# Split-precision (F32R hi/lo) sum-of-squares matmul for the ffn0, mix1 and ffn1 norms

A Trainium2 kernel in raw Bass, reviewed for correctness before it was run.

## The reference

~~~python
import math
import jax, jax.numpy as jnp
from jax import lax
import numpy as np
D_MODEL = 1024
BATCH = 1
SEQ = 512
DEPTH = 2
N_MEM = 256
NORM_EPS = 1e-6
ROPE_THETA = 500000.0
HEAD_DIM = 64
ROT_DIM = HEAD_DIM // 4
BLOCK = 128
LRU_WIDTH = D_MODEL
LRU_HEADS = 4
LRU_HEAD_DIM = LRU_WIDTH // LRU_HEADS
CONV_WIDTH = 4
LRU_C = 8.0
B_HEADS = 8
B_WIDTH = B_HEADS * HEAD_DIM
DILATED_PATTERN = ((128, 1), (512, 4), (2048, 16))
C_HEADS = 16
C_KV_HEADS = 2
C_WINDOW = 128
C_Q_WIDTH = C_HEADS * HEAD_DIM
C_KV_WIDTH = C_KV_HEADS * HEAD_DIM
C_QKV = C_Q_WIDTH + 2 * C_KV_WIDTH
XA_HEADS = 4
XA_HEAD_DIM = 128
XA_WIDTH = XA_HEADS * XA_HEAD_DIM
D_FF = -(-8 * D_MODEL // (3 * 256)) * 256
AB_IN = 2 * LRU_WIDTH + 3 * B_WIDTH
AB_SPLITS = (LRU_WIDTH, 2 * LRU_WIDTH, 2 * LRU_WIDTH + B_WIDTH, 2 * LRU_WIDTH + 2 * B_WIDTH)
AB_OUT = LRU_WIDTH + B_WIDTH
N_EVEN = (DEPTH + 1) // 2
N_ODD = DEPTH // 2
NEG = -1e30
kernel_name = "hybrid_rglru_dilated_swa_sink_block"
def rms_norm(x, g):
    xf = x.astype(jnp.float32)
    xf = xf * lax.rsqrt(jnp.mean(xf * xf, axis=-1, keepdims=True) + NORM_EPS)
    return (xf * g.astype(jnp.float32)).astype(x.dtype)
def rope_tables(L):
    inv = ROPE_THETA ** (-jnp.arange(0, ROT_DIM, 2, dtype=jnp.float32) / ROT_DIM)
    ang = jnp.arange(L, dtype=jnp.float32)[:, None] * inv[None, :]
    return jnp.cos(ang), jnp.sin(ang)
def partial_rope(x, cos, sin):
    half = ROT_DIM // 2
    cos = cos.astype(x.dtype)
    sin = sin.astype(x.dtype)
    x1 = x[..., :half]
    x2 = x[..., half:ROT_DIM]
    return jnp.concatenate([x1 * cos - x2 * sin, x2 * cos + x1 * sin, x[..., ROT_DIM:]], axis=-1)
def banded_attention(q, k, v, max_dist, sinks=None):
    Bsz, Hq, L, hd = q.shape
    Hkv = k.shape[1]
    G = Hq // Hkv
    nb = -(-L // BLOCK)
    Lp = nb * BLOCK
    pad = ((0, 0), (0, 0), (0, Lp - L), (0, 0))
    qb = jnp.pad(q, pad).reshape(Bsz, Hkv, G, nb, BLOCK, hd)
    kb = jnp.pad(k, pad).reshape(Bsz, Hkv, nb, BLOCK, hd)
    vb = jnp.pad(v, pad).reshape(Bsz, Hkv, nb, BLOCK, hd)
    def band(t):
        prev = jnp.pad(t, ((0, 0), (0, 0), (1, 0), (0, 0), (0, 0)))[:, :, :nb]
        return jnp.concatenate([prev, t], axis=3)
    kband, vband = band(kb), band(vb)
    s = jnp.einsum('bhgnqd,bhnkd->bhgnqk', qb, kband).astype(jnp.float32) * (hd ** -0.5)
    blk = jnp.arange(nb)[:, None, None]
    qpos = blk * BLOCK + jnp.arange(BLOCK)[None, :, None]
    kpos = (blk - 1) * BLOCK + jnp.arange(2 * BLOCK)[None, None, :]
    dist = qpos - kpos
    mask = (dist >= 0) & (dist <= max_dist) & (kpos >= 0)
    s = jnp.where(mask, s, NEG)
    m = jnp.max(s, axis=-1, keepdims=True)
    if sinks is not None:
        sk = sinks.astype(jnp.float32).reshape(1, Hkv, G, 1, 1, 1)
        m = jnp.maximum(m, sk)
        e = jnp.exp(s - m)
        den = jnp.sum(e, axis=-1, keepdims=True) + jnp.exp(sk - m)
    else:
        e = jnp.exp(s - m)
        den = jnp.sum(e, axis=-1, keepdims=True)
    p = e / den
    lse = (m + jnp.log(den))[..., 0]
    o = jnp.einsum('bhgnqk,bhnkd->bhgnqd', p.astype(v.dtype), vband)
    o = o.reshape(Bsz, Hq, Lp, hd)[:, :, :L]
    lse = lse.reshape(Bsz, Hq, Lp)[:, :, :L]
    return o, lse
def dilated_attention(q, k, v):
    Bsz, H, L, hd = q.shape
    outs, lses = [], []
    for window, d in DILATED_PATTERN:
        Ld = L // d
        def to_strided(t):
            return t.reshape(Bsz, H, Ld, d, hd).transpose(0, 1, 3, 2, 4).reshape(Bsz, H * d, Ld, hd)
        o, lse = banded_attention(to_strided(q), to_strided(k), to_strided(v), window // d)
        outs.append(o.reshape(Bsz, H, d, Ld, hd).transpose(0, 1, 3, 2, 4).reshape(Bsz, H, L, hd))
        lses.append(lse.reshape(Bsz, H, d, Ld).transpose(0, 1, 3, 2).reshape(Bsz, H, L))
    w = jax.nn.softmax(jnp.stack(lses, axis=0), axis=0)
    o = jnp.sum(w[..., None] * jnp.stack(outs, axis=0).astype(jnp.float32), axis=0)
    return o.astype(q.dtype)
def causal_depthwise_conv(x, w, b):
    L = x.shape[1]
    xp = jnp.pad(x, ((0, 0), (CONV_WIDTH - 1, 0), (0, 0)))
    y = b + xp[:, 0:L] * w[0]
    for tap in range(1, CONV_WIDTH):
        y = y + xp[:, tap:tap + L] * w[tap]
    return y
def block_diag_linear(x, w, b):
    Bsz, L, _ = x.shape
    xh = x.reshape(Bsz, L, LRU_HEADS, LRU_HEAD_DIM)
    y = jnp.einsum('blhi,hij->blhj', xh, w) + b
    return y.reshape(Bsz, L, LRU_WIDTH)
def rg_lru(x, wa, ba, wx, bx, lam):
    r = jax.nn.sigmoid(block_diag_linear(x, wa, ba).astype(jnp.float32))
    i = jax.nn.sigmoid(block_diag_linear(x, wx, bx).astype(jnp.float32))
    log_a = -LRU_C * r * jax.nn.softplus(-lam.astype(jnp.float32))
    a = jnp.exp(log_a)
    u = jnp.sqrt(-jnp.expm1(2.0 * log_a)) * (i * x.astype(jnp.float32))
    def combine(left, right):
        a1, b1 = left
        a2, b2 = right
        return a1 * a2, a2 * b1 + b2
    _, h = lax.associative_scan(combine, (a, u), axis=1)
    return h.astype(x.dtype)
def lru_dilated_mixer(h, cos, sin, w_in, conv_w, conv_b, wa, ba, wx, bx, lam, w_out):
    Bsz, L, _ = h.shape
    proj = h @ w_in
    x_br, y_br, q, k, v = jnp.split(proj, list(AB_SPLITS), axis=-1)
    rec = rg_lru(causal_depthwise_conv(x_br, conv_w, conv_b), wa, ba, wx, bx, lam) * jax.nn.gelu(y_br)
    def heads(t):
        return t.reshape(Bsz, L, B_HEADS, HEAD_DIM).transpose(0, 2, 1, 3)
    q = partial_rope(heads(q), cos, sin)
    k = partial_rope(heads(k), cos, sin)
    att = dilated_attention(q, k, heads(v)).transpose(0, 2, 1, 3).reshape(Bsz, L, B_WIDTH)
    return jnp.concatenate([rec, att], axis=-1) @ w_out
def swa_sink_mixer(h, cos, sin, w_qkv, b_qkv, sinks, w_out, b_out):
    Bsz, L, _ = h.shape
    proj = h @ w_qkv + b_qkv
    q, k, v = jnp.split(proj, [C_Q_WIDTH, C_Q_WIDTH + C_KV_WIDTH], axis=-1)
    q = partial_rope(q.reshape(Bsz, L, C_HEADS, HEAD_DIM).transpose(0, 2, 1, 3), cos, sin)
    k = partial_rope(k.reshape(Bsz, L, C_KV_HEADS, HEAD_DIM).transpose(0, 2, 1, 3), cos, sin)
    v = v.reshape(Bsz, L, C_KV_HEADS, HEAD_DIM).transpose(0, 2, 1, 3)
    o, _ = banded_attention(q, k, v, C_WINDOW - 1, sinks)
    return o.transpose(0, 2, 1, 3).reshape(Bsz, L, C_Q_WIDTH) @ w_out + b_out
def memory_cross_attention(h, mem_n, wq, wkv, wo):
    Bsz, L, _ = h.shape
    M = mem_n.shape[1]
    q = (h @ wq).reshape(Bsz, L, XA_HEADS, XA_HEAD_DIM)
    k, v = jnp.split(mem_n @ wkv, 2, axis=-1)
    k = k.reshape(Bsz, M, XA_HEADS, XA_HEAD_DIM)
    v = v.reshape(Bsz, M, XA_HEADS, XA_HEAD_DIM)
    s = jnp.einsum('blhd,bmhd->bhlm', q, k).astype(jnp.float32) * (XA_HEAD_DIM ** -0.5)
    p = jax.nn.softmax(s, axis=-1)
    o = jnp.einsum('bhlm,bmhd->blhd', p.astype(v.dtype), v).reshape(Bsz, L, XA_WIDTH)
    return o @ wo
def swiglu(h, w_gate_up, w_down):
    gate, up = jnp.split(h @ w_gate_up, 2, axis=-1)
    return (jax.nn.silu(gate) * up) @ w_down
def setup_inputs(seed: int = 0) -> dict:
    key = jax.random.key(seed)
    ks = jax.random.split(key, 32)
    f32 = jnp.float32
    def nrm(k, shape, fan_in):
        return jax.random.normal(k, shape, f32) * (fan_in ** -0.5)
    def gain(k, shape):
        return 1.0 + 0.02 * jax.random.normal(k, shape, f32)
    def small(k, shape):
        return 0.01 * jax.random.normal(k, shape, f32)
    a_c = jax.random.uniform(ks[8], (N_EVEN, LRU_WIDTH), f32, 0.9, 0.999)
    a0 = a_c ** (1.0 / LRU_C)
    lru_lambda = jnp.log(a0) - jnp.log1p(-a0)
    return {
        "x": jax.random.normal(ks[0], (BATCH, SEQ, D_MODEL), f32),
        "mem": jax.random.normal(ks[1], (BATCH, N_MEM, D_MODEL), f32),
        "mix_norm": gain(ks[2], (DEPTH, D_MODEL)),
        "ab_w_in": nrm(ks[3], (N_EVEN, D_MODEL, AB_IN), D_MODEL),
        "lru_conv_w": nrm(ks[4], (N_EVEN, CONV_WIDTH, LRU_WIDTH), CONV_WIDTH),
        "lru_conv_b": small(ks[5], (N_EVEN, LRU_WIDTH)),
        "lru_wa": nrm(ks[6], (N_EVEN, LRU_HEADS, LRU_HEAD_DIM, LRU_HEAD_DIM), LRU_HEAD_DIM),
        "lru_ba": small(ks[7], (N_EVEN, LRU_HEADS, LRU_HEAD_DIM)),
        "lru_wx": nrm(ks[9], (N_EVEN, LRU_HEADS, LRU_HEAD_DIM, LRU_HEAD_DIM), LRU_HEAD_DIM),
        "lru_bx": small(ks[10], (N_EVEN, LRU_HEADS, LRU_HEAD_DIM)),
        "lru_lambda": lru_lambda,
        "ab_w_out": nrm(ks[11], (N_EVEN, AB_OUT, D_MODEL), AB_OUT),
        "c_w_qkv": nrm(ks[12], (N_ODD, D_MODEL, C_QKV), D_MODEL),
        "c_b_qkv": small(ks[13], (N_ODD, C_QKV)),
        "c_sinks": 0.5 * jax.random.normal(ks[14], (N_ODD, C_HEADS), f32),
        "c_w_out": nrm(ks[15], (N_ODD, C_Q_WIDTH, D_MODEL), C_Q_WIDTH),
        "c_b_out": small(ks[16], (N_ODD, D_MODEL)),
        "xa_norm": gain(ks[17], (DEPTH, D_MODEL)),
        "xa_mem_norm": gain(ks[18], (DEPTH, D_MODEL)),
        "xa_wq": nrm(ks[19], (DEPTH, D_MODEL, XA_WIDTH), D_MODEL),
        "xa_wkv": nrm(ks[20], (DEPTH, D_MODEL, 2 * XA_WIDTH), D_MODEL),
        "xa_wo": nrm(ks[21], (DEPTH, XA_WIDTH, D_MODEL), XA_WIDTH),
        "ffn_norm": gain(ks[22], (DEPTH, D_MODEL)),
        "ffn_w_gate_up": nrm(ks[23], (DEPTH, D_MODEL, 2 * D_FF), D_MODEL),
        "ffn_w_down": nrm(ks[24], (DEPTH, D_FF, D_MODEL), D_FF),
        "final_norm": gain(ks[25], (D_MODEL,)),
    }
def reference(x, mem, mix_norm, ab_w_in, lru_conv_w, lru_conv_b, lru_wa, lru_ba, lru_wx, lru_bx,
              lru_lambda, ab_w_out, c_w_qkv, c_b_qkv, c_sinks, c_w_out, c_b_out, xa_norm,
              xa_mem_norm, xa_wq, xa_wkv, xa_wo, ffn_norm, ffn_w_gate_up, ffn_w_down, final_norm):
    cos, sin = rope_tables(x.shape[1])
    h = x
    for layer in range(DEPTH):
        j = layer // 2
        hn = rms_norm(h, mix_norm[layer])
        if layer % 2 == 0:
            h = h + lru_dilated_mixer(hn, cos, sin, ab_w_in[j], lru_conv_w[j], lru_conv_b[j],
                                      lru_wa[j], lru_ba[j], lru_wx[j], lru_bx[j], lru_lambda[j],
                                      ab_w_out[j])
        else:
            h = h + swa_sink_mixer(hn, cos, sin, c_w_qkv[j], c_b_qkv[j], c_sinks[j],
                                   c_w_out[j], c_b_out[j])
        h = h + memory_cross_attention(rms_norm(h, xa_norm[layer]), rms_norm(mem, xa_mem_norm[layer]),
                                       xa_wq[layer], xa_wkv[layer], xa_wo[layer])
        h = h + swiglu(rms_norm(h, ffn_norm[layer]), ffn_w_gate_up[layer], ffn_w_down[layer])
    return rms_norm(h, final_norm)
_drawn_inputs = setup_inputs
def setup_inputs(seed=0):
    import zlib
    import numpy as np
    out = dict(_drawn_inputs(seed))
    spreads = {}
    factors = {'mix_norm': 4.425,
     'lru_ba': 8.0,
     'lru_bx': 8.0,
     'c_b_qkv': 6.196,
     'c_sinks': 24.403,
     'c_b_out': 18.15,
     'xa_norm': 8.0,
     'xa_mem_norm': 8.0,
     'ffn_norm': 2.81,
     'final_norm': 7.865}
    for name, (base, spread) in spreads.items():
        noise = np.random.default_rng([zlib.crc32(name.encode()), seed]).standard_normal(out[name].shape)
        drawn = base * np.exp(spread * noise) if base else spread * noise
        out[name] = __import__('jax').numpy.asarray(drawn.astype(out[name].dtype))
    for name, factor in factors.items():
        out[name] = (out[name] * factor).astype(out[name].dtype)
    return out
~~~

## The kernel before

This version passed the check below.

Parts that the change does not touch are left out, as marked.

~~~python
import concourse.bass as bass
from concourse import mybir
from contextlib import ExitStack
F32 = mybir.dt.float32
F32R = mybir.dt.float32r
ALU = mybir.AluOpType
ACT = mybir.ActivationFunctionType
AX = mybir.AxisListType
P = 128
T = 512
D = 1024
DB = D // P
TB = T // P
M = 256
MB = M // P
LRU_HEADS = 4
B_HEADS = 8
C_HEADS = 16
HD = 64
XH = 4
D_FF = 2816
EPS = 1e-6
LRU_C = 8.0
CONV = 4
NEG = -1e30
BANK = 512
SLOTS = 4
CHUNK = (12, 10)
STAGES = [("in_x", 2, 4), ("in_q", 1, 4), ("gates", 4, 1), ("in_k", 1, 4),
# ... lines 30 to 32 left out
        STAGES += [("qkv_q0", 1, 4), ("qkv_kv", 1, 2), ("window", 2, 4), ("out1", 2, 4)]
    STAGES += [(f"xq{_l}", 1, 4), (f"xattn{_l}", 2, 2), (f"xo{_l}", 2, 2),
               (f"up{_l}0", CHUNK[0] // 2, 4), (f"down{_l}0", 2, CHUNK[0] // 2),
               (f"up{_l}1", CHUNK[1] // 2, 4), (f"down{_l}1", 2, CHUNK[1] // 2)]
GROUP0, UNIT0, GROUPS = {}, {}, {}
_g = _u = 0
for _n, _ng, _nu in STAGES:
    GROUP0[_n], UNIT0[_n], GROUPS[_n] = _g, _u, _ng
    _g += _ng
    _u += _ng * _nu
UNITS = _u
LAST_BY_TOKEN = 3
OUT0_ROWS = (4, 0, 1, 2, 3, 5)
STEPS, Y_UNITS = 12, 8
PAIRS, Q_UNITS = C_HEADS // 2, 4
PACKS = ((0, 1, 2, 8), (3, 4, 5), (6, 7))
PACK0 = 64
SPREAD1 = (PACK0 + 176, PACK0 + 48, 32)
ROT = HD // 4
NORMS = ("mix0", "xa0", "ffn0", "mix1", "xa1", "ffn1")
NORM = {n: i for i, n in enumerate(NORMS)}
COL = {}
_c = 0
for _n, _w in [(f"g_{n}", DB) for n in NORMS] + [("g_mem0", DB), ("g_mem1", DB), ("conv_w", CONV * DB), ("conv_b", DB),
                                                ("ba", DB), ("bx", DB), ("lam", DB), ("b_qkv", 10), ("b_out", DB),
                                                ("sinks", C_HEADS), ("eps", 1)]:
    COL[_n] = _c
    _c += _w
NCOL = _c
FIRST_TURN = {2: 2, 4: 3, 6: 4, 7: 5}
WARM = 18
QUARTERS = 4
def split_turns(second, end):
    if end - second == 2:
        return {-1: end, 2: end + 1, 3: end + 2, 5: end + 3, 7: end + 4, DB: end + 6}
    return {-1: second + 3, 0: min(second + 4, end + 2), 1: min(second + 5, end + 2), 2: min(second + 6, end + 2),
            3: end + 2, 5: end + 3, 7: end + 4, DB: end + 6}
def xattn_plan():
    return dict(scores=[(i, 0, M, M * i) for i in range(TB)], reduces=[(0, TB, M)], probs=[(M * i, M) for i in range(TB)],
                turns=[(M * i + P * j, BANK * j + P * i) for j in range(MB) for i in range(TB)],
                t_width=MB * BANK, values=[(j, BANK * j, 0, T, j == 0) for j in range(MB)], width=TB * M)
def window_plan():
    chunks = ((0, 1), (2, 3))
# ... lines 76 to 78 left out
    blocks = [[(i, j, start[i] + P * (j - first[i])) for i in c for j in range(first[i], i + 1)] for c in chunks]
    return dict(chunks=chunks, first=first, wide=wide, start=start, base=[start[c[0]] for c in chunks], blocks=blocks,
                c_wide=[P * len(b) for b in blocks], width=sum(wide))
def mixer_plan():
    chunks = ((0, 1), (2,), (3,))
    start = [P * i * (i + 1) // 2 for i in range(TB)]
    blocks = [[(i, j, start[i] + P * j) for i in c for j in range(i + 1)] for c in chunks]
    return dict(chunks=chunks, start=start, base=[start[c[0]] for c in chunks], blocks=blocks,
                c_wide=[P * len(b) for b in blocks], width=10 * P)
def trunk(nc, x, mem, w_in, w_gates, w_out0, w_qkv, w_out1, xa_wq, xa_wkv, xa_wo, w_gate_up, w_down,
          vectors, gains, mask0, mask1, rope_cos, rope_sin, identity, out):
    ctx = ExitStack()
    with ctx:
        base = 16512
        top = [base]
        def at(name, shape, dt, offset):
            return nc.alloc_sbuf_tensor_at(name, shape, dt, offset=offset)
        def zone(nbytes):
            top[0] += nbytes
            return top[0] - nbytes
        z_h = zone(4 * DB * T)
        z_zh, z_zl = zone(4 * DB * T), zone(4 * DB * T)
# ... lines 101 to 135 left out
        rope0 = [at(f"rope0_{i}", [P, T], F32, z_fh + 2048 * (8 + i)) for i in range(2)]
        pack0 = [at(f"pack0_{i}", [P, T], F32, o) for i, o in enumerate((z_fh + 2048 * 11, z_fl + 2048 * 8))]
        m0 = at("m0", [P, TB * P], F32, z_fl + 2048 * 11)
        v0 = at("v0", [P, TB, 512], F32, z_v)
# ... lines 140 to 146 left out
        y_in = at("y_in", [P, 2, T], F32, z_mv)
        gain = at("gain", [P, D], F32, z_x + 8192)
        row_sq = at("row_sq", [P, 2 * TB, BANK], F32, z_zh)
        y_out = at("y_out", [P, TB, D], F32, z_zl)
        sq = at("sq", [P, 2, T], F32, z_const)
        acc = at("acc", [P, T], F32, z_const + 4096)
        rstd = at("rstd", [P, T], F32, z_const + 6144)
        ident = at("ident", [P, P], F32, z_const + 8192)
        ones = at("ones", [P, P], F32, z_const + 8704)
        vec = at("vec", [P, NCOL], F32, z_const + 9216)
        z_small = z_const + 9216 + (4 * NCOL + 31) // 32 * 32
        small = at("small", [P, 8 * 8], F32, z_small)
        neg_sinks = at("neg_sinks", [P, C_HEADS], F32, z_small + 32)
        root = at("root", [P, 1], F32, z_small + 4640)
        stat = at("stat", [P, 3, 6, TB], F32, z_small + 256)
        cos_t = at("cos_t", [P, T], F32, z_small + 544)
        sin_t = at("sin_t", [P, T], F32, z_small + 2592)
        rms_tok = at("rms_tok", [P, 2 * TB], F32, z_small + 4672)
        stat0 = at("stat0", [P, 3, 5, 2 * TB], F32, z_small + 4704)
        mem_rstd = at("mem_rstd", [P, M], F32, z_small + 5184)
        rms_q = at("rms_q", [P, 2 * TB], F32, z_small + 6208)
        assert z_small + 6240 <= nc.sbuf_usable_end, (z_small + 6240, nc.sbuf_usable_end)
        ps = ctx.enter_context(nc.psum_tensor("ps", [P, 8, BANK], F32))
        flat = ps[:, :, :].rearrange("p b n -> p (b n)")
        def bank(group, m):
            return (group % 2) * 4 + m
        def sem(name):
            return ctx.enter_context(nc.semaphore(name))
        def v(name, m=0, n=1):
            return vec[:, COL[name] + m:COL[name] + m + n]
        s_ident, s_vec, s_rope, s_mask = [sem(n) for n in ("s_ident", "s_vec", "s_rope", "s_mask")]
        s_x = [sem(f"s_x_quarter{i}") for i in range(QUARTERS)]
        s_mem = sem("s_mem")
        s_raw = [sem(f"s_raw{i}") for i in range(SLOTS)]
        s_begun = sem("s_weight_begun")
        s_hi = sem("s_weight_hi")
        s_lo = sem("s_weight_lo")
        s_used = sem("s_weight_used")
        s_free = [sem("s_banks_free0"), sem("s_banks_free1")]
        s_done = {n: sem(f"s_done_{n}") for n, _, _ in STAGES if n[:2] not in ("up", "do") and "attn" not in n and n not in ("mixer", "window")}
        s_done |= {n: sem(f"s_done_{n}") for n in ("down00", "down01", "down10")}
        s_ff = sem("s_ff_tiles")
        s_ff_gate, s_ff_silu, s_ff_up = sem("s_ff_gate"), sem("s_ff_silu"), sem("s_ff_up")
        s_ff_prod, s_ff_hi, s_ff_lo = sem("s_ff_prod"), sem("s_ff_hi"), sem("s_ff_lo")
        s_h = sem("s_h")
        s_sq = sem("s_sq")
        s_acc = sem("s_acc")
        s_zh = sem("s_z_hi")
        s_zl = sem("s_z_lo")
        s_sum = sem("s_sum")
        s_rms = sem("s_rms")
        s_tok_sum, s_tok_rms, s_tok = sem("s_token_sum"), sem("s_token_rms"), sem("s_token_rstd")
        s_qk = sem("s_qk_scaled")
        s_rstd = sem("s_rstd")
        s_dve, s_act = sem("s_dve_chain"), sem("s_act_chain")
        s_const = sem("s_const")
        s_xp, s_c0, s_xc = sem("s_x_scaled"), sem("s_conv_first"), sem("s_conv")
        s_xch, s_xcl = sem("s_conv_hi"), sem("s_conv_lo")
        s_y_done, s_y, s_yg = sem("s_y_done"), sem("s_y_scaled"), sem("s_gelu")
        s_sp_e, s_sp = sem("s_exp_lambda"), sem("s_softplus")
        s_gate, s_gx = sem("s_gate_i"), sem("s_gated_input")
        s_at, s_lq, s_ls = sem("s_decay"), sem("s_one_minus_a2"), sem("s_input_scale")
        s_rec, s_rech, s_recl = sem("s_rec"), sem("s_rec_hi"), sem("s_rec_lo")
        s_v0 = sem("s_v0")
        s_qkv1, s_qkv1b, s_q1_done = sem("s_qkv1"), sem("s_qkv1_biased"), sem("s_q1_done")
        s_pack, s_spread = [sem(f"s_pack{i}") for i in range(3)], [sem(f"s_spread{i}") for i in range(3)]
        s_rot = sem("s_packs_rotated")
        s_v1p, s_v1 = sem("s_v1_turned"), sem("s_v1")
        s_ms, s_mem_sum = sem("s_mem_rms"), sem("s_mem_sum")
# ... lines 216 to 221 left out
        ATTN = {}
        for name in ("xattn0", "xattn1"):
# ... lines 224 to 228 left out
            homes = [z_turned, z_turned + 8 * a["t_width"], z_x]
            a["prob_th"] = [at(f"prob_th_{name}{i}", [P, a["t_width"]], F32R, o) for i, o in enumerate(homes)]
            a["prob_tl"] = [at(f"prob_tl_{name}{i}", [P, a["t_width"]], F32R, o + 4 * a["t_width"]) for i, o in enumerate(homes)]
            assert z_turned + 16 * a["t_width"] <= z_raw
            for s in ("scores", "max", "read", "exp", "rden", "prob", "turned", "pt", "head", "o_hi", "o_lo",
# ... lines 234 to 489 left out
        def _(pe):
# ... lines 491 to 497 left out
            def group(g_static, g, u0_static, u0, units, rhs, done, n=T, before=None, hook=None, first=0, last=None,
                      attention_told=False, only=False, hook_at=None):
                for j in range(first, units if last is None else last):
# ... lines 501 to 507 left out
                    half = (u0_static + j) % SLOTS
                    for x_, (m, kk) in enumerate(order):
                        k = 2 * j + kk
                        if before and m == 0:
# ... lines 512 to 519 left out
            def stage(name, units, rhs, done, ready=None, norm=None, first=0):
                g0, u0, ng = GROUP0[name], UNIT0[name], GROUPS[name]
                hook = (lambda: (memory_sum if norm == "mem" else norm_sum)(norm, g0 + 1)) if norm else None
                group(g0, g0, u0, u0, units, rhs, done, before=ready, hook=hook, first=first, only=ng == 1,
                      hook_at={"mix0": (3, 2), "mem": (3, 4)}.get(norm))
                if norm == "mem":
                    pe.wait_ge(s_ms, 7)
                elif norm and ng > 1:
                    pe.wait_ge(s_rms, NORM[norm] + 1)
                if norm == "mix0":
                    pe.wait_ge(s_tok_rms, 1)
                rest, at_g, at_u = ng - 1, g0 + 1, u0 + units
                def body(i):
                    for s in range(2):
                        group(at_g + s, at_g + s + 2 * i, at_u + units * s, at_u + units * s + 2 * units * i,
                              units, rhs, done)
                if 2 * units % SLOTS == 0:
                    if rest // 2:
                        loop(pe, rest // 2, body)
                    if rest % 2:
                        group(at_g + rest - 1, at_g + rest - 1, at_u + units * (rest - 1),
                              at_u + units * (rest - 1), units, rhs, done)
                else:
                    for s in range(rest):
                        group(at_g + s, at_g + s, at_u + units * s, at_u + units * s, units, rhs, done)
            def ahead(name, units, rhs, done, ready, told=True):
                g0, u0 = GROUP0[name], UNIT0[name]
                return lambda j: group(g0, g0, u0, u0, units, rhs, done, before=ready, first=j, last=j + 1,
                                       attention_told=told)
            def norm_sum(norm, g):
                pe.wait_ge(s_acc, NORM[norm] + 1)
                if g >= 2:
                    pe.wait_ge(s_free[g % 2], free_needed(g))
                if norm == "mix0":
                    for t in range(TB):
                        ins = pe.matmul(ps[:, bank(g, 2), t:t + 1], acc[:, t * P:(t + 1) * P], ones[:, 0:1],
                                        start=True, stop=True)
                    ins.then_inc(s_tok_sum, 1)
                if norm[:2] == "xa":
                    for t in range(TB):
                        ins = pe.matmul(ps[:, bank(g, 3), t:t + 1], acc[:, t * P:(t + 1) * P], ones[:, 0:1],
                                        start=True, stop=True)
                    ins.then_inc(s_sum, 1)
                    return
                pe.matmul(ps[:, bank(g, 3), :], ones[:], acc[:], start=True, stop=True).then_inc(s_sum, 1)
            def memory_sum(norm, g):
                pe.wait_ge(s_ms, 5)
                pe.wait_ge(s_free[g % 2], free_needed(g))
                pe.matmul(ps[:, bank(g, 2), 0:M], ones[:], mem_rstd[:], start=True, stop=True)
                for t in range(MB):
                    ins = pe.matmul(ps[:, bank(g, 3), t:t + 1], mem_rstd[:, t * P:(t + 1) * P], ones[:, 0:1],
                                    start=True, stop=True)
                ins.then_inc(s_mem_sum, 1)
            def z(k):
                return z_hi[:, k, :], z_lo[:, k, :]
            def f(k):
                return f_hi[:, k, :], f_lo[:, k, :]
            def z_ready(norm):
                return lambda k: pe.wait_ge(s_zl, NORM[norm] * DB + k + 1)
            def attention(a, l, fill, next_unit):
                g = GROUP0[a["name"]]
                pe.wait_ge(s_free[g % 2], free_needed(g))
                def scores(n):
                    if n == 0:
                        pe.wait_ge(s_xl, 8 * l + 2)
# ... lines 585 to 588 left out
                    for i, k0_, nk, c in a["scores"]:
                        o = flat[:, b0 + c:b0 + c + nk]
                        qh, ql = qx_hi[:, n, i * P:(i + 1) * P], qx_lo[:, n, i * P:(i + 1) * P]
                        kh, kl = mk_hi[:, n, k0_:k0_ + nk], mk_lo[:, n, k0_:k0_ + nk]
                        ins = pe.matmul(o, qh, kh, start=True, stop=False)
                        if n == 0 and i == 0:
                            ins.then_inc(s_used, 1)
                        pe.matmul(o, qh, kl, start=False, stop=False)
                        ins = pe.matmul(o, ql, kh, start=False, stop=True)
                    ins.then_inc(a["s_scores"], 1)
                def turns(n):
# ... lines 600 to 658 left out
            def memory_values(l, j, tiles=range(MB)):
# ... lines 660 to 663 left out
                for t in tiles:
# ... lines 665 to 673 left out
                    if j == 3:
                        ins.then_inc(a["s_filler"], 1)
            pe.wait_ge(s_const, 1)
            def warm(count):
                for _ in range(count):
# ... lines 679 to 788 left out
            for l in (0, 1):
                if l:
                    stage("qkv_q0", 4, z, s_done["qkv_q0"], ready=z_ready("mix1"), norm="mix1")
                    pe.wait_ge(s_rms, NORM["mix1"] + 1)
                    g, u0 = GROUP0["qkv_kv"], UNIT0["qkv_kv"]
                    pe.wait_ge(s_free[g % 2], free_needed(g))
# ... lines 795 to 987 left out
        def _(dve):
# ... lines 989 to 991 left out
            def low_part(u, u_static):
                slot = u_static % SLOTS
                dve.wait_ge(s_hi, u + 1)
                dve.tensor_tensor(w_lo[:, slot], raw[:, slot], w_hi[:, slot].bitcast(F32), ALU.subtract).then_inc(s_lo, 1)
            def low_to(u1):
                for u in range(told[0], min(u1, UNITS)):
                    low_part(u, u)
                told[0] = max(told[0], min(u1, UNITS))
            def residual(norm, done, bias=None, group0=0, norm_next=True, units=()):
                turn = split_turns(*units) if done else {}
                def low(m):
                    dve.wait_ge(s_zh, NORM[norm] * DB + m + 1)
                    dve.scalar_tensor_tensor(z_lo[:, m, :], h[:, m, :], v(f"g_{norm}", m), z_hi[:, m, :].bitcast(F32),
                                             ALU.mult, ALU.subtract).then_inc(s_zl, 1)
                    dve.wait_ge(s_sq, NORM[norm] * DB + m + 1)
                    if m == 0:
                        ins = dve.tensor_copy(acc[:], sq[:, 0, :])
                    else:
                        ins = dve.tensor_tensor(acc[:], acc[:], sq[:, m % 2, :], ALU.add)
                    if m == DB - 1:
                        ins.then_inc(s_acc, 1)
                    else:
                        link(ins)
                if done:
                    low_to(turn[-1])
                for m in range(DB if done else 0):
                    dve.wait_ge(done, m + 1)
                    b = bank(group0 + m // 4, m % 4)
                    if bias:
                        ins = dve.scalar_tensor_tensor(h[:, m, :], ps[:, b, :], v(bias, m), h[:, m, :], ALU.add, ALU.add)
                    else:
                        ins = dve.tensor_tensor(h[:, m, :], ps[:, b, :], h[:, m, :], ALU.add)
                    link(ins)
                    dve.nop().then_inc(s_free[b // 4], 1)
                    if norm_next:
                        dve.nop().then_inc(s_h, 1)
                        if m:
                            low(m - 1)
                    low_to(turn.get(m, 0))
                if norm_next:
                    for m in range(DB - 1 if done else 0, DB):
                        low(m)
                        if not done:
                            low_to(FIRST_TURN.get(m, 0))
                if done:
                    low_to(turn[DB])
            def one_over_rms(norm):
                dve.wait_ge(s_rms, NORM[norm] + 1)
                if norm[:2] == "xa":
                    link(dve.reciprocal(rms_q[:, TB:], rms_q[:, TB:]))
                    dve.tensor_scalar(rms_q[:, 0:TB], rms_q[:, TB:], P ** -0.5, None, ALU.mult).then_inc(s_rstd, 1)
                else:
                    dve.reciprocal(rstd[:], sq[:, 0, :]).then_inc(s_rstd, 1)
                dve.wait_ge(s_rstd, NORM[norm] + 1)
            def scaled(dst, g, m, done, count, free=1):
                dve.wait_ge(done, count)
                b = bank(g, m)
                link(dve.tensor_tensor(dst, ps[:, b, :], rstd[:], ALU.mult))
                dve.nop().then_inc(s_free[b // 4], free)
            def rotate(rows, tmp, tiles):
                r = slice(0, 32 * tiles)
                swap = list(range(8, 16)) + list(range(8)) + list(range(24, 32)) + list(range(16, 24))
                link(dve.stream_shuffle(tmp[0][r, :], rows[r, :], swap))
                dve.tensor_tensor(tmp[1][r, :], rows[r, :], cos_t[r, :], ALU.mult)
                link(dve.tensor_tensor(tmp[0][r, :], tmp[0][r, :], sin_t[r, :], ALU.mult))
                dve.tensor_tensor(rows[r, :], tmp[1][r, :], tmp[0][r, :], ALU.add).then_inc(s_rot, 1)
            def memory_squares():
                dve.wait_ge(s_ms, 4)
# ... lines 1060 to 1066 left out
            def memory_low(l, tiles=range(DB)):
                for m in tiles:
                    dve.wait_ge(s_mh, DB * l + m + 1)
                    dve.scalar_tensor_tensor(mem_lo[l][:, m, :], (mem_x0, mem_x1)[l][:, m, :], v(f"g_mem{l}", m),
                                             mem_hi[l][:, m, :].bitcast(F32), ALU.mult, ALU.subtract).then_inc(s_ml, 1)
            def keys_scaled(a):
                for n in range(XH):
# ... lines 1074 to 1076 left out
            def keys_low(l):
                for b in range(2):
                    dve.wait_ge(s_xh, 8 * l + b + 1)
                    dve.tensor_tensor(mk_lo[:, 2 * b:2 * b + 2, :], mk[:, 2 * b:2 * b + 2, :],
                                      mk_hi[:, 2 * b:2 * b + 2, :].bitcast(F32), ALU.subtract).then_inc(s_xl, 1)
            def values_low(a, l, t):
                dve.wait_ge(s_xh, 8 * l + 6 + t + 1)
                dve.scalar_tensor_tensor(mv_lo[:, t, :], ps[:, a["o_banks"][t], :], small[:, t:t + 1],
                                         mv_hi[:, t, :].bitcast(F32), ALU.mult, ALU.subtract).then_inc(s_xl, 1)
            def query_low(l, t):
                g = GROUP0[f"xq{l}"]
                dve.wait_ge(s_xh, 8 * l + 2 + t + 1)
                dve.tensor_tensor(qx_lo[:, t, :], ps[:, bank(g, t), :], qx_hi[:, t, :].bitcast(F32), ALU.subtract).then_inc(s_xl, 1)
            def output(a, tile, k):
                dve.wait_ge(a["s_o_hi"], tile + 1)
                dve.tensor_tensor(f_lo[:, k, :], ps[:, a["o_banks"][tile % 2], :], f_hi[:, k, :].bitcast(F32),
                                  ALU.subtract).then_inc(a["s_o_lo"], 1)
            def attention(a, l):
                u0 = UNIT0[a["name"]]
                def maxima(n):
# ... lines 1097 to 1100 left out
                    link(dve.tensor_reduce(st[:, 0, 0:TB], flat[:, s0 + c:s0 + c + k * w].rearrange("p (k w) -> p k w", w=w),
                                           AX.X, ALU.max, negate=True))
                    dve.tensor_tensor(st[:, 1, 0:TB], st[:, 0, 0:TB], rms_q[:, 0:TB], ALU.mult).then_inc(a["s_max"], 1)
                def denominator(n):
# ... lines 1105 to 1107 left out
                def turned(n):
                    if n >= 3:
                        dve.wait_ge(a["s_head"], n - 2)
                    for half in range(2):
                        dve.wait_ge(s_pth, 2 * XH * l + 2 * n + half + 1)
                        c, t0 = slice(BANK * half, BANK * (half + 1)), (a["bank"](4) + half) * BANK
                        dve.tensor_tensor(a["prob_tl"][n % 3][:, c], flat[:, t0:t0 + BANK],
                                          a["prob_th"][n % 3][:, c].bitcast(F32), ALU.subtract).then_inc(a["s_pt"], 1)
                keys_low(l)
                for t in range(4):
# ... lines 1118 to 1125 left out
                maxima(2)
                low_to(u0 + 4)
                maxima(3)
                turned(0)
                denominator(2)
                low_to(u0 + 5)
                turned(1)
                denominator(3)
                values_low(a, l, 0)
                values_low(a, l, 1)
                turned(2)
                output(a, 0, 0)
                low_to(u0 + 6)
                output(a, 1, 1)
                turned(3)
                low_to(u0 + 7)
                output(a, 2, 2)
                low_to(u0 + 8)
                output(a, 3, 3)
                dve.wait_ge(a["s_o_lo"], XH)
                dve.nop().then_inc(s_free[(GROUP0[a["name"]] + 1) % 2], 4)
            dve.memset(ones[:], 1.0).then_inc(s_const, 1)
            for b in range(2):
                link(dve.memset(xpad[b][:, 0:CONV - 1], 0.0))
            dve.wait_ge(s_vec, 16)
            lam, S = v("lam", 0, DB), [small[:, 8 * i:8 * i + 8] for i in range(8)]
            link(dve.scalar_tensor_tensor(S[1], lam, -1.0, lam, ALU.mult, ALU.max))
            link(dve.tensor_scalar(S[1], S[1], -1.0, None, ALU.mult))
            dve.nop().then_inc(s_sp_e, 1)
            low_to(1)
            residual("mix0", None)
            memory_squares()
            one_over_rms("mix0")
            dve.wait_ge(s_tok_rms, 1)
            dve.reciprocal(rms_tok[:, TB:], rms_tok[:, 0:TB]).then_inc(s_tok, 1)
            def conv(m):
                dve.wait_ge(s_c0, m + 1)
                for tap in range(1, CONV):
                    ins = dve.scalar_tensor_tensor(xc[:, m, :], xpad[m % 2][:, tap:tap + T],
                                                   v("conv_w", tap * DB + m), xc[:, m, :], ALU.mult, ALU.add)
                    if tap < CONV - 1:
                        link(ins)
                ins.then_inc(s_xc, 1)
            def conv_low(m):
                dve.wait_ge(s_xch, m + 1)
                dve.tensor_tensor(f_lo[:, m, :], xc[:, m, :], f_hi[:, m, :].bitcast(F32), ALU.subtract).then_inc(s_xcl, 1)
            for m0_ in (0, 4):
                for i in range(6):
# ... lines 1174 to 1235 left out
            def rec_low(m):
                dve.wait_ge(s_rech, m + 1)
                dve.tensor_tensor(f_lo[:, m, :], xc[:, m, :], f_hi[:, m, :].bitcast(F32), ALU.subtract).then_inc(s_recl, 1)
            mx_unit = UNIT0["mixer"]
            dve.wait_ge(s_mask, 16)
# ... lines 1241 to 1316 left out
            for l in (0, 1):
                if l:
# ... lines 1319 to 1327 left out
                    def rotate_pack(g):
                        dve.wait_ge(s_pack[g], (PACK0 if g < 2 else 0) + 16 * len(PACKS[g]))
                        rotate(pack[g % 2], rope1, len(PACKS[g]))
                    def window_maxima(p, c):
# ... lines 1332 to 1449 left out
                for c in range(2):
# ... lines 1451 to 1454 left out
                    def ff_group(i, s, g_static):
# ... lines 1456 to 1473 left out
                        for p in range(2):
                            tile = bass.ds(4 * i + (2 * s + p), 1)
                            dve.wait_ge(s_ff_hi, 2 * n + p + 1)
                            dve.tensor_tensor(f_lo[:, tile, :], ff_u[:, p:p + 1, :], f_hi[:, tile, :].bitcast(F32),
                                              ALU.subtract).then_inc(s_ff_lo, 1)
                        dve.wait_ge(s_ff_lo, 2 * n + 2)
                        low_next(2)
# ... lines 1481 to 1490 left out
                    if (l, c) != (1, 1):
                        residual("mix1", s_done[f"down{l}{c}"], group0=GROUP0[f"down{l}{c}"], norm_next=c == 1,
                                 units=(down0 + CHUNK[c] // 2, down0 + CHUNK[c]))
            last_g, last_u = GROUP0["down11"], UNIT0["down11"]
# ... lines 1495 to 1505 left out
                dve.wait_ge(s_rstd, len(NORMS) + t + 1)
                dve.scalar_tensor_tensor(y_out[:, t, BANK:], ps[:, bank(last_g + 1, t), :], small[:, 16 + t:17 + t],
                                         gain[:, BANK:], ALU.mult, ALU.mult).then_inc(s_fin_o[1], 1)
        @block.scalar
        def _(act):
            def residual(norm):
                def high(dst, m):
                    act.activation(dst[:, m, :], h[:, m, :], ACT.Identity, scale=v(f"g_{norm}", m)).then_inc(s_zh, 1)
                if norm != "mix0":
                    act.activation(root[:], v("eps"), ACT.Sqrt)
                for m in range(DB):
                    if norm == "mix0":
                        act.wait_ge(s_x[m // 2], 16)
                    else:
                        act.wait_ge(s_h, (NORM[norm] - 1) * DB + m + 1)
                    high(z_hi, m)
                    if m >= 2:
                        act.wait_ge(s_zl, NORM[norm] * DB + m)
                    act.activation(sq[:, m % 2, :], h[:, m, :], ACT.Square).then_inc(s_sq, 1)
                if norm == "mix0":
                    memory_squares()
                act.wait_ge(s_sum, NORM[norm] + 1)
                if norm == "mix0":
                    act.wait_ge(s_tok_sum, 1)
                    act.activation(rms_tok[:, 0:TB], ps[:, bank(GROUP0["in_x"] + 1, 2), 0:TB], ACT.Sqrt, bias=v("eps"),
                                   scale=1.0 / D).then_inc(s_tok_rms, 1)
                if norm[:2] == "xa":
                    act.activation(rms_q[:, TB:], ps[:, rms_bank[norm], 0:TB], ACT.Sqrt, bias=v("eps"),
                                   scale=1.0 / D).then_inc(s_rms, 1)
                    return
                act.activation(sq[:, 0, :], ps[:, rms_bank[norm], :], ACT.Sqrt, bias=v("eps"),
                               scale=1.0 / D).then_inc(s_rms, 1)
            rms_bank = {"mix0": bank(GROUP0["in_x"] + 1, 3), "mix1": bank(GROUP0["qkv_q0"] + 1, 3)}
            for l in (0, 1):
                rms_bank[f"xa{l}"] = bank(GROUP0[f"xq{l}"] + 1, 3)
                rms_bank[f"ffn{l}"] = bank(GROUP0[f"up{l}0"] + 1, 3)
            def memory_squares():
                act.wait_ge(s_mem, 16)
                for b in range(4):
                    act.activation(mem_sq[:, 2 * b:2 * b + 2, :].rearrange("p a n -> p (a n)"),
                                   mem_x0[:, 2 * b:2 * b + 2, :].rearrange("p a n -> p (a n)"), ACT.Square).then_inc(s_ms, 1)
            def memory_root():
                act.wait_ge(s_mem_sum, 1)
# ... lines 1549 to 1556 left out
            def output(a, tile, k):
                act.wait_ge(a["s_head"], tile + 1)
                act.activation(f_hi[:, k, :], ps[:, a["o_banks"][tile % 2], :], ACT.Copy).then_inc(a["s_o_hi"], 1)
            def attention(a, l):
                def exps(n):
# ... lines 1562 to 1565 left out
                    s0 = BANK * (a["bank"](0) + 2 * (n % 2))
                    for i, (c, w) in enumerate(a["probs"]):
                        ins = act.activation(a["prob"][n % 3][:, c:c + w], flat[:, s0 + c:s0 + c + w], ACT.Exp,
                                             bias=st[:, 1, i:i + 1], scale=rms_q[:, i:i + 1], accum_out=st[:, 2, i:i + 1])
# ... lines 1570 to 1572 left out
                def turned(n):
# ... lines 1574 to 1576 left out
                    for half in range(2):
                        t0 = (a["bank"](4) + half) * BANK
                        act.activation(a["prob_th"][n % 3][:, BANK * half:BANK * (half + 1)], flat[:, t0:t0 + BANK],
                                       ACT.Copy).then_inc(s_pth, 1)
                def values_high(t):
                    act.wait_ge(a["s_filler"], t + 1)
                    act.activation(mv_hi[:, t, :], ps[:, a["o_banks"][t], :], ACT.Copy, scale=small[:, t:t + 1]).then_inc(s_xh, 1)
                act.activation(root[:], v("eps"), ACT.Exp)
                act.wait_ge((mx, wn)[l]["s_filled"], XH)
                for b in range(2):
                    act.activation(mk_hi[:, 2 * b:2 * b + 2, :].rearrange("p a n -> p (a n)"),
                                   mk[:, 2 * b:2 * b + 2, :].rearrange("p a n -> p (a n)"), ACT.Copy).then_inc(s_xh, 1)
                name, g = f"xq{l}", GROUP0[f"xq{l}"]
                for t in range(4):
                    act.wait_ge(s_done[name], t + 1)
                    act.activation(qx_hi[:, t, :], ps[:, bank(g, t), :], ACT.Copy).then_inc(s_xh, 1)
                exps(0)
                exps(1)
# ... lines 1595 to 1608 left out
            act.dma_start(ident[:], identity).then_inc(s_ident, 16)
            act.wait_ge(s_const, 1)
            act.activation(root[:], ones[:, 0:1], ACT.Sqrt)
            act.wait_ge(s_vec, 16)
            residual("mix0")
            memory_high(0)
            for m0_ in (0, 4):
                for i in range(5):
# ... lines 1617 to 1621 left out
                    if i >= 1:
                        act.wait_ge(s_xc, m)
                        act.activation(f_hi[:, m - 1, :], xc[:, m - 1, :], ACT.Copy).then_inc(s_xch, 1)
            memory_root()
            act.wait_ge(s_sp_e, 1)
# ... lines 1627 to 1672 left out
            def rec_high(m):
                act.wait_ge(s_rec, m + 1)
                act.activation(f_hi[:, m, :], xc[:, m, :], ACT.Copy).then_inc(s_rech, 1)
            def mixer_exps(s):
                p, c = divmod(s, 3)
# ... lines 1678 to 1684 left out
            def mixer_copied(p, e, c):
# ... lines 1686 to 1692 left out
                act.activation(mx["prob_t"][n][:, c0:c0 + w], ps[:, mx["t_banks"][(3 * n + c) % 2], 0:w],
                               ACT.Copy).then_inc(mx["s_pt_act"], 1)
            for s in range(STEPS + 5):
                if output_of(s) is not None:
# ... lines 1697 to 1710 left out
            for l in (0, 1):
                if l:
# ... lines 1713 to 1742 left out
                    def window_copied(p, e):
# ... lines 1744 to 1748 left out
                        act.activation(wn["prob_t"][n][:, c0:c0 + w], ps[:, wn["t_banks"][1], 0:w],
                                       ACT.Copy).then_inc(wn["s_pt_act"], 1)
                    def q_biased(t):
                        n = t + 1 if t < 4 else t + 3
# ... lines 1753 to 1766 left out
                    act.activation(v1[:, :, :].rearrange("p a n -> p (a n)"), ps[:, wn["t_banks"][0], :],
                                   ACT.Copy).then_inc(s_v1, 1)
                    q_biased(4)
                    q_biased(5)
# ... lines 1771 to 1817 left out
                for c in range(2):
                    n0 = (D_FF // P * l + sum(CHUNK[:c])) // 2
                    def ff_group(i, s):
# ... lines 1821 to 1824 left out
                        for p in range(2):
                            act.wait_ge(s_ff_prod, 2 * n + p + 1)
                            act.activation(f_hi[:, bass.ds(4 * i + (2 * s + p), 1), :], ff_u[:, p:p + 1, :],
                                           ACT.Copy).then_inc(s_ff_hi, 1)
                    groups = CHUNK[c] // 2
                    def body(i):
# ... lines 1831 to 1856 left out
def tables():
# ... lines 1858 to 1869 left out
    mask1 = np.tile(pair, (1, TB)).astype(np.float32)
# ... lines 1871 to 1874 left out
    cos16, sin16 = np.tile(cos, (P // (rot // 2), 1)), np.tile(np.concatenate([-sin, sin]), (P // rot, 1))
# ... lines 1876 to 1878 left out
def kernel(**inputs):
# ... lines 1880 to 1903 left out
    args = {k: nc.dram_tensor(f"in_{k}", w.shape, mybir.dt.from_np(w.dtype), kind="ExternalInput").ap()
            for k, w in arrays.items()}
    out = nc.dram_tensor("out", (T, D), F32, kind="ExternalOutput").ap()
# ... lines 1907 to 1910 left out
~~~

## The change

For the three norms named in `SPLIT`, the change replaces the full-fp32 ones-matmul that sums squares across partitions with two F32R matmuls over a high and a low part of `acc`. ScalarE rounds `acc` into `acc_hi`. VectorE subtracts to get `acc_lo` in place over `acc`, and TensorE accumulates both parts into the same PSUM bank. `acc_hi` borrows the space of `rstd`, which is not live then, and `ones_r` shares the bytes of `ones`, so no extra SBUF is needed. Two new semaphores, `s_ach` and `s_acl`, order the three engines.

~~~diff
--- before.py
+++ after.py
@@ -50,8 +50,9 @@
 SPREAD1 = (PACK0 + 176, PACK0 + 48, 32)
 ROT = HD // 4
 NORMS = ("mix0", "xa0", "ffn0", "mix1", "xa1", "ffn1")
 NORM = {n: i for i, n in enumerate(NORMS)}
+SPLIT = {n: i for i, n in enumerate(("ffn0", "mix1", "ffn1"))}
 COL = {}
 _c = 0
 for _n, _w in [(f"g_{n}", DB) for n in NORMS] + [("g_mem0", DB), ("g_mem1", DB), ("conv_w", CONV * DB), ("conv_b", DB),
                                                 ("ba", DB), ("bx", DB), ("lam", DB), ("b_qkv", 10), ("b_out", DB),
@@ -164,8 +165,10 @@
         rms_tok = at("rms_tok", [P, 2 * TB], F32, z_small + 4672)
         stat0 = at("stat0", [P, 3, 5, 2 * TB], F32, z_small + 4704)
         mem_rstd = at("mem_rstd", [P, M], F32, z_small + 5184)
         rms_q = at("rms_q", [P, 2 * TB], F32, z_small + 6208)
+        ones_r = at("ones_r", [P, P], F32R, z_const + 8704)
+        acc_hi, acc_lo = at("acc_hi", [P, T], F32R, z_const + 6144), at("acc_lo", [P, T], F32R, z_const + 4096)
         assert z_small + 6240 <= nc.sbuf_usable_end, (z_small + 6240, nc.sbuf_usable_end)
         ps = ctx.enter_context(nc.psum_tensor("ps", [P, 8, BANK], F32))
         flat = ps[:, :, :].rearrange("p b n -> p (b n)")
         def bank(group, m):
@@ -190,8 +193,9 @@
         s_ff_prod, s_ff_hi, s_ff_lo = sem("s_ff_prod"), sem("s_ff_hi"), sem("s_ff_lo")
         s_h = sem("s_h")
         s_sq = sem("s_sq")
         s_acc = sem("s_acc")
+        s_ach, s_acl = sem("s_acc_hi"), sem("s_acc_lo")
         s_zh = sem("s_z_hi")
         s_zl = sem("s_z_lo")
         s_sum = sem("s_sum")
         s_rms = sem("s_rms")
@@ -546,9 +550,12 @@
                 g0, u0 = GROUP0[name], UNIT0[name]
                 return lambda j: group(g0, g0, u0, u0, units, rhs, done, before=ready, first=j, last=j + 1,
                                        attention_told=told)
             def norm_sum(norm, g):
-                pe.wait_ge(s_acc, NORM[norm] + 1)
+                if norm in SPLIT:
+                    pe.wait_ge(s_acl, SPLIT[norm] + 1)
+                else:
+                    pe.wait_ge(s_acc, NORM[norm] + 1)
                 if g >= 2:
                     pe.wait_ge(s_free[g % 2], free_needed(g))
                 if norm == "mix0":
                     for t in range(TB):
@@ -559,8 +566,12 @@
                     for t in range(TB):
                         ins = pe.matmul(ps[:, bank(g, 3), t:t + 1], acc[:, t * P:(t + 1) * P], ones[:, 0:1],
                                         start=True, stop=True)
                     ins.then_inc(s_sum, 1)
+                    return
+                if norm in SPLIT:
+                    pe.matmul(ps[:, bank(g, 3), :], ones_r[:], acc_hi[:], start=True, stop=False)
+                    pe.matmul(ps[:, bank(g, 3), :], ones_r[:], acc_lo[:], start=False, stop=True).then_inc(s_sum, 1)
                     return
                 pe.matmul(ps[:, bank(g, 3), :], ones[:], acc[:], start=True, stop=True).then_inc(s_sum, 1)
             def memory_sum(norm, g):
                 pe.wait_ge(s_ms, 5)
@@ -1034,8 +1045,11 @@
                         if not done:
                             low_to(FIRST_TURN.get(m, 0))
                 if done:
                     low_to(turn[DB])
+                if norm in SPLIT:
+                    dve.wait_ge(s_ach, SPLIT[norm] + 1)
+                    dve.tensor_tensor(acc_lo[:], acc[:], acc_hi[:].bitcast(F32), ALU.subtract).then_inc(s_acl, 1)
             def one_over_rms(norm):
                 dve.wait_ge(s_rms, NORM[norm] + 1)
                 if norm[:2] == "xa":
                     link(dve.reciprocal(rms_q[:, TB:], rms_q[:, TB:]))
@@ -1143,9 +1157,10 @@
                 low_to(u0 + 8)
                 output(a, 3, 3)
                 dve.wait_ge(a["s_o_lo"], XH)
                 dve.nop().then_inc(s_free[(GROUP0[a["name"]] + 1) % 2], 4)
-            dve.memset(ones[:], 1.0).then_inc(s_const, 1)
+            link(dve.memset(ones[:], 1.0))
+            dve.tensor_copy(ones_r[:], ones[:]).then_inc(s_const, 1)
             for b in range(2):
                 link(dve.memset(xpad[b][:, 0:CONV - 1], 0.0))
             dve.wait_ge(s_vec, 16)
             lam, S = v("lam", 0, DB), [small[:, 8 * i:8 * i + 8] for i in range(8)]
@@ -1523,8 +1538,11 @@
                         act.wait_ge(s_zl, NORM[norm] * DB + m)
                     act.activation(sq[:, m % 2, :], h[:, m, :], ACT.Square).then_inc(s_sq, 1)
                 if norm == "mix0":
                     memory_squares()
+                if norm in SPLIT:
+                    act.wait_ge(s_acc, NORM[norm] + 1)
+                    act.activation(acc_hi[:], acc[:], ACT.Copy).then_inc(s_ach, 1)
                 act.wait_ge(s_sum, NORM[norm] + 1)
                 if norm == "mix0":
                     act.wait_ge(s_tok_sum, 1)
                     act.activation(rms_tok[:, 0:TB], ps[:, bank(GROUP0["in_x"] + 1, 2), 0:TB], ACT.Sqrt, bias=v("eps"),
~~~

## The check

The check is the build for the chip, then a run in the instruction-level simulator with its race detector on. The run must end, and the outputs must be finite and agree with the reference within bounds. The ways it can end:

A. it passes
B. a data race: two accesses to the same memory (SBUF, PSUM or DRAM) that nothing orders, a PSUM bank conflict among them
C. a semaphore race: a wait that different increments can meet, or an increment or clear that is not ordered with a wait and can change what the wait sees
D. deadlock or hang: instructions wait on each other for ever, whether the build finds the cycle, the simulator stops, or the run times out
E. NaN or inf turns up in an output or on the way
F. wrong values: finite, but they differ from the reference by more than the check allows
G. a read of memory that was never written or still holds another tile's data, or an access out of bounds
H. the build refuses the kernel: no space, an operand or instruction that the hardware rules do not allow, or a check of the builder such as low-precision accumulation
I. the chip stops the program with an error

## The review, before the run

**Semaphore counts (highest risk).** The new block at the end of the VectorE `residual` runs under `if norm in SPLIT:` alone. It does not test `norm_next`. The callers therefore decide how often it runs.

The feed-forward loop calls `residual("mix1", s_done[f"down{l}{c}"], ..., norm_next=c == 1, ...)` for every `(l, c)` except `(1, 1)`. Three calls pass the name "mix1": (0,0), (0,1) and (1,0). Only (0,1) forms a norm. The other two pass the name as a placeholder and only add `down` into `h`.

Trace call (0,0), with `SPLIT["mix1"] = 1`:
- VectorE adds the eight tiles, skips every `low(m)`, runs `low_to(turn[DB])`, then reaches `dve.wait_ge(s_ach, 2)`.
- `s_ach` is incremented only in the ScalarE `residual`, once per SPLIT norm. At this point ffn0 has made it 1.
- The second increment belongs to ScalarE's `residual("mix1")`. That first waits `s_h >= (3 - 1) * 8 + 1 = 17`, and later `s_acc >= 4`.
- `s_h` stands at 16 after xa0 and ffn0, because mix0 has `done=None` and a `norm_next=False` call adds nothing. `s_acc` stands at 3.
- Both advance only in VectorE's (0,1) call, which follows the stuck wait in the same queue.

VectorE waits on ScalarE, and ScalarE's increment needs a later VectorE instruction. TensorE and ScalarE then starve in chunk 1, since the `w_lo` parts and the ff products all come from VectorE. Nothing else raises `s_ach`.

If that wait were somehow met, `s_acl` would be raised five times (ffn0, 00, 01, ffn1, 10) against three expected. TensorE's `s_acl` waits would then no longer name the right event. The block belongs under `norm_next`.

**ffn0, the first use.** The `s_acc` value for ffn0 is 3, and ScalarE waits for 3. `s_ach` becomes 1, VectorE waits for 1, and TensorE waits `s_acl >= 1`. The counts match here.

TensorE's wait now also stands behind `low_to(turn[DB])`, up to unit end+6, whose last slot needs unit end+1 used. The default hook position is in lines left out. A hook late in the four-unit first group satisfies this, and an earlier one would only produce the same kind of hang sooner.

**acc / acc_lo (same bytes).** ScalarE reads `acc` after `s_acc`. VectorE overwrites it only after `s_ach`. VectorE's last `acc` write is ordered to its own read through the same two semaphores. Safe.

**acc_hi / rstd (same bytes).** ScalarE's write follows `s_acc`, which follows the linked `scaled` reads on VectorE. The later `reciprocal` into `rstd` follows TensorE → `s_sum` → ScalarE → `s_rms`, so both matmuls have finished. No other reader of `rstd` is visible.

**ones / ones_r (same bytes).** The memset is linked before the in-place copy, and `s_const` now sits on the copy. 1.0 survives F32R rounding, so the remaining fp32 users of `ones` see the same value.

**PSUM.** The pair goes into `bank(g, 3)` with `start=True, stop=False`, then `start=False, stop=True`, after the same `s_free` wait. This is a normal accumulation group of 512 fp32, one bank, as the Trainium skill's page "PSUM — Partial Sum Buffer" requires. The increment is on the last matmul.

**Dtypes and build.** Both operands are F32R, written by instructions with F32R outputs, as the kernel already does for `z_hi`/`z_lo`. Sizes are [128,512] and [128,128], and the new tensors fit inside existing zones.

**Numerics.** Hi plus lo retains nearly all of fp32 for a sum of positive squares, so no concern.

**Least trusted place.** The unguarded `dve.wait_ge(s_ach, SPLIT[norm] + 1)` when `residual` is called for `down00`.

A 2%, B 2%, C 1%, D 92%, E 0.5%, F 1%, G 0.5%, H 1%, I 0%.
Forecast: D.

## The result

The version read memory that it had not written, or went out of bounds.

~~~text
RuntimeError: Attempt to read data for sbuf tensor ones_105 (id: 62) accessed memory that's potentially conflicting with
  - ones_r_117 (line 96, 
~~~

## The repair

A later version passed the same check. Against the failing version:

~~~diff
--- before.py
+++ after.py
@@ -147,32 +147,32 @@
         lru_d = at("lru_d", [P, 4, T], F32, z_mk)
         y_in = at("y_in", [P, 2, T], F32, z_mv)
         gain = at("gain", [P, D], F32, z_x + 8192)
         row_sq = at("row_sq", [P, 2 * TB, BANK], F32, z_zh)
         y_out = at("y_out", [P, TB, D], F32, z_zl)
         sq = at("sq", [P, 2, T], F32, z_const)
         acc = at("acc", [P, T], F32, z_const + 4096)
         rstd = at("rstd", [P, T], F32, z_const + 6144)
         ident = at("ident", [P, P], F32, z_const + 8192)
-        ones = at("ones", [P, P], F32, z_const + 8704)
+        ones_r = at("ones_r", [P, P], F32R, z_const + 8704)
+        ones = ones_r[:].bitcast(F32)
         vec = at("vec", [P, NCOL], F32, z_const + 9216)
         z_small = z_const + 9216 + (4 * NCOL + 31) // 32 * 32
         small = at("small", [P, 8 * 8], F32, z_small)
         neg_sinks = at("neg_sinks", [P, C_HEADS], F32, z_small + 32)
         root = at("root", [P, 1], F32, z_small + 4640)
         stat = at("stat", [P, 3, 6, TB], F32, z_small + 256)
         cos_t = at("cos_t", [P, T], F32, z_small + 544)
         sin_t = at("sin_t", [P, T], F32, z_small + 2592)
         rms_tok = at("rms_tok", [P, 2 * TB], F32, z_small + 4672)
         stat0 = at("stat0", [P, 3, 5, 2 * TB], F32, z_small + 4704)
         mem_rstd = at("mem_rstd", [P, M], F32, z_small + 5184)
         rms_q = at("rms_q", [P, 2 * TB], F32, z_small + 6208)
-        ones_r = at("ones_r", [P, P], F32R, z_const + 8704)
         acc_hi, acc_lo = at("acc_hi", [P, T], F32R, z_const + 6144), at("acc_lo", [P, T], F32R, z_const + 4096)
         assert z_small + 6240 <= nc.sbuf_usable_end, (z_small + 6240, nc.sbuf_usable_end)
         ps = ctx.enter_context(nc.psum_tensor("ps", [P, 8, BANK], F32))
         flat = ps[:, :, :].rearrange("p b n -> p (b n)")
         def bank(group, m):
             return (group % 2) * 4 + m
         def sem(name):
             return ctx.enter_context(nc.semaphore(name))
         def v(name, m=0, n=1):
@@ -1038,23 +1038,23 @@
                         dve.nop().then_inc(s_h, 1)
                         if m:
                             low(m - 1)
                     low_to(turn.get(m, 0))
                 if norm_next:
                     for m in range(DB - 1 if done else 0, DB):
                         low(m)
                         if not done:
                             low_to(FIRST_TURN.get(m, 0))
+                if norm_next and norm in SPLIT:
+                    dve.wait_ge(s_ach, SPLIT[norm] + 1)
+                    dve.tensor_tensor(acc_lo[:], acc[:], acc_hi[:].bitcast(F32), ALU.subtract).then_inc(s_acl, 1)
                 if done:
                     low_to(turn[DB])
-                if norm in SPLIT:
-                    dve.wait_ge(s_ach, SPLIT[norm] + 1)
-                    dve.tensor_tensor(acc_lo[:], acc[:], acc_hi[:].bitcast(F32), ALU.subtract).then_inc(s_acl, 1)
             def one_over_rms(norm):
                 dve.wait_ge(s_rms, NORM[norm] + 1)
                 if norm[:2] == "xa":
                     link(dve.reciprocal(rms_q[:, TB:], rms_q[:, TB:]))
                     dve.tensor_scalar(rms_q[:, 0:TB], rms_q[:, TB:], P ** -0.5, None, ALU.mult).then_inc(s_rstd, 1)
                 else:
                     dve.reciprocal(rstd[:], sq[:, 0, :]).then_inc(s_rstd, 1)
                 dve.wait_ge(s_rstd, NORM[norm] + 1)
             def scaled(dst, g, m, done, count, free=1):
@@ -1152,20 +1152,19 @@
                 low_to(u0 + 6)
                 output(a, 1, 1)
                 turned(3)
                 low_to(u0 + 7)
                 output(a, 2, 2)
                 low_to(u0 + 8)
                 output(a, 3, 3)
                 dve.wait_ge(a["s_o_lo"], XH)
                 dve.nop().then_inc(s_free[(GROUP0[a["name"]] + 1) % 2], 4)
-            link(dve.memset(ones[:], 1.0))
-            dve.tensor_copy(ones_r[:], ones[:]).then_inc(s_const, 1)
+            dve.memset(ones, 1.0).then_inc(s_const, 1)
             for b in range(2):
                 link(dve.memset(xpad[b][:, 0:CONV - 1], 0.0))
             dve.wait_ge(s_vec, 16)
             lam, S = v("lam", 0, DB), [small[:, 8 * i:8 * i + 8] for i in range(8)]
             link(dve.scalar_tensor_tensor(S[1], lam, -1.0, lam, ALU.mult, ALU.max))
             link(dve.tensor_scalar(S[1], S[1], -1.0, None, ALU.mult))
             dve.nop().then_inc(s_sp_e, 1)
             low_to(1)
             residual("mix0", None)
~~~

## Which parts matter

Each of these was run through the same check:

- only the part of the repair at lines 156 to 156 (from `ones = at("ones", [P, P], F32, z_const + 8704)`) of the failing version: read memory that it had not written, or went out of bounds ("RuntimeError: Attempt to read data for sbuf tensor ones_r_105 (id: 62) accessed memory that's potentially conflicting with /   - ones_r_117 (line 96, ")
- only the part of the repair at lines 1047 to 1051 (from `if done:`) of the failing version: read memory that it had not written, or went out of bounds, as before
- the repair without its part at lines 169 to 169 (from `ones_r = at("ones_r", [P, P], F32R, z_const + 8704)`) of the failing version: read memory that it had not written, or went out of bounds ("RuntimeError: Attempt to read data for sbuf tensor ones_r_117 (id: 74) accessed memory that's potentially conflicting with /   - ones_r_105 (line 96, ")
- the repair without its part at lines 1047 to 1051 (from `if done:`) of the failing version: deadlocked ("DeadlockException: Deadlock detected! / simulate(): machine quiescent with 42 timeline(s) still parked — deadlock: /   core 0 I-10271: parked on SemWait { wait: SyncWait { sync_type: semaphore, id: 136, ant_name: Some("s_ff_gate"), wait_mode: sem_ge_reg, wait_value: None, wait_reg: Some("Activation_tmp_10268") }, receive_overhead_ns: 8 }")
- the repair without its part at lines 1161 to 1162 (from `link(dve.memset(ones[:], 1.0))`) of the failing version: passed the check

## Why

**The fault.** The change gives one piece of SBUF two tensors: `ones = at("ones", [P, P], F32, z_const + 8704)` and `ones_r = at("ones_r", [P, P], F32R, z_const + 8704)`. VectorE writes the bytes under the first name with `link(dve.memset(ones[:], 1.0))`. It then rewrites all of them under the second with `dve.tensor_copy(ones_r[:], ones[:]).then_inc(s_const, 1)`. From then on the last writer is `ones_r`, and no printed line writes `ones` again.

Reads under the old name go on. ScalarE waits for `s_const` and runs `act.activation(root[:], ones[:, 0:1], ACT.Sqrt)`. TensorE uses `ones[:, 0:1]` and `ones[:]` in `norm_sum` and `memory_sum`. The simulator refuses such a read: `sbuf tensor ones_105` conflicts with `ones_r_117`. The message does not name the reading instruction. The ScalarE line is the earliest one printed, but left-out lines such as `warm` may read `ones` too.

**What the rule is.** Overlap alone is not refused. `acc`/`acc_lo` and `rstd`/`acc_hi` also share bytes, and the repair keeps them and passes. Each of those is rewritten whole under its own name before it is read under that name.

Dtype is not the cause either. In two of the partial runs both conflicting tensors are called `ones_r` and are F32R, and the refusal remains:
- With only line 156 changed, the copy still writes the second `ones_r`, and the read of `ones_r_105` is refused.
- With line 169 left in place, `ones` is a view of the first tensor and `ones_r` names the second. Only the first is written, so the read of `ones_r_117` is refused, the other way round.

**What removes it.** Two parts of the repair are needed together: line 156 (`ones_r` allocated once, `ones = ones_r[:].bitcast(F32)`) and the deletion at line 169. Then one tensor owns the bytes and both dtypes are views of it. Nothing about the bytes or the order changes, so this satisfies the ownership check and does not correct a value. The repair's change at 1161 to 1162 is not needed, since the repair without that part passed with the copy still there.

**A second fault behind the first.** The repair without its part at 1047 to 1051 deadlocks. In VectorE's queue, the call `residual("mix1", ..., norm_next=c == 1, ...)` for `down00` comes before the one for `down01`. In the former, unguarded, VectorE stands at `dve.wait_ge(s_ach, SPLIT[norm] + 1)`, that is `s_ach >= 2`, with `s_ach` at 1 from ffn0.

The second increment is in ScalarE's `residual("mix1")`. That first waits for `s_h >= 17` while `s_h` is 16, and the next call printed that raises it is VectorE's for `down01`. So VectorE waits for ScalarE, whose increment needs VectorE's later call. `if norm_next and norm in SPLIT:` removes that cycle; it is a real cure. The tool names an Activation wait on `s_ff_gate`, which fits ScalarE starving in chunk 1. Its full list of 42 is not printed, and the lines that raise `s_ff_gate` are left out.

That repair part alone leaves the read error as before, so the two faults are separate.

**Not settled.** The same repair part also moves the block in front of `low_to(turn[DB])`. The guard without the move, and the move without the guard, were not run, so whether the move is needed is open.

## On a chip

Nothing shown suggests that the shared bytes would do harm on a chip: the copy rewrites 1.0 in place, `link` and `s_const` order it before the readers, and the run that kept the copy with a single tensor passed. The objection is the checker's, and this rests on the code and that run. The second fault, the unmet `s_ach` wait, would hang there too: the Trainium skill's page "Debugging Trainium Hangs" names unsatisfiable semaphore waits as a cause.

## The review in hindsight

The review missed the first failure and gave G 0.5%. The step that went wrong is under "ones / ones_r (same bytes)": "1.0 survives F32R rounding, so the remaining fp32 users of `ones` see the same value." It showed that order and value were right and took that to be enough. It did not ask under which tensor's name the bytes were last written before each read.

The code shows the difference. `acc`, `acc_lo`, `acc_hi` and `rstd` are each written whole under their own name before the reads that are printed. `ones` is written once, overwritten as `ones_r`, and then read as `ones`, for example in `act.activation(root[:], ones[:, 0:1], ACT.Sqrt)`, right after `s_const` rises.

The hang it forecast is real. The run of the repair without lines 1047 to 1051 deadlocked, and the count of `s_ach` and `s_h` in the review explains it, as does its remark that the block belongs under `norm_next`. It comes second because `down00` lies later in the kernel, while `ones` is read near the start. Having found one certain failure, the review did go on to the earlier `ones` lines, but it judged them by order and value alone.

## What to carry to other kernels

When a change lays a second tensor over bytes already in use, list each read and check that the last write to those bytes was made under the same tensor; equal values and correct ordering do not satisfy this simulator. If a constant that a memset writes is to be read in two dtypes with no rewrite in between, as `ones` and `ones_r` are here, allocate the buffer once and take a bitcast view, and check that the value written is valid in both, as the memset's 1.0 is here. When a wait is added to a helper, go through every call of it, those with an option such as `norm_next` off included, and count the increments. After finding one fault, look for another that the run would reach sooner.
